# A change to a kernel

A Trainium2 kernel in Tile. Each change is traced through the code before it is run; then its result is given, and at the end why.

## The inputs

From the reference program:

~~~python
D_MODEL = 1024
BATCH = 1
SEQ = 512
DEPTH = 1
MEM_LEN = 256
EPS = 1e-6
GDN_HEADS = 4
GDN_DK = 128
GDN_DV = 128
GDN_CONV = 4
GDN_CHUNK = 64
QK_A = GDN_HEADS * GDN_DK
V_A = GDN_HEADS * GDN_DV
QKV_A = 2 * QK_A + V_A
CONV_CH = 512
CONV_K = 31
XA_HEADS = 4
XA_DH = 128
XA_W = XA_HEADS * XA_DH
N_BRANCH = 3
FFN_DIM = 2816
FFN_CONV = 3
IN_DIM = QKV_A + GDN_HEADS + GDN_HEADS + V_A + 2 * CONV_CH + XA_W + N_BRANCH * D_MODEL
kernel_name = "hybrid_gdn_conformer_xattn_block"
_drawn_inputs = setup_inputs
def setup_inputs(seed: int = 0) -> dict:
    key = jax.random.key(seed)
    ks = jax.random.split(key, 32)
    f32 = jnp.float32
    L = DEPTH
    def nrm(k, shape, fan_in):
        return jax.random.normal(k, shape, f32) * (fan_in ** -0.5)
    def gain(k, shape):
        return 1.0 + 0.02 * jax.random.normal(k, shape, f32)
    def bias(k, shape):
        return 0.02 * jax.random.normal(k, shape, f32)
    dt = jnp.exp(jax.random.uniform(ks[5], (L, GDN_HEADS), f32, math.log(1e-3), math.log(1e-1)))
    return {
        'x': jax.random.normal(ks[0], (BATCH, SEQ, D_MODEL), f32),
        'mem': jax.random.normal(ks[1], (BATCH, MEM_LEN, D_MODEL), f32),
        'norm_mix': gain(ks[2], (L, D_MODEL)),
        'w_in': nrm(ks[3], (L, D_MODEL, IN_DIM), D_MODEL),
        'gdn_conv_w': nrm(ks[4], (L, GDN_CONV, QKV_A), GDN_CONV),
        'gdn_dt_bias': dt + jnp.log(-jnp.expm1(-dt)),
        'gdn_a_log': jnp.log(jax.random.uniform(ks[6], (L, GDN_HEADS), f32, 1.0, 16.0)),
        'gdn_norm': gain(ks[7], (L, GDN_DV)),
        'w_gdn_out': nrm(ks[8], (L, V_A, D_MODEL), V_A),
        'cc_glu_b': bias(ks[9], (L, 2 * CONV_CH)),
        'cc_dw_w': nrm(ks[10], (L, CONV_K, CONV_CH), CONV_K),
        'cc_dw_b': bias(ks[11], (L, CONV_CH)),
        'cc_ln_w': gain(ks[12], (L, CONV_CH)),
        'cc_ln_b': bias(ks[13], (L, CONV_CH)),
        'w_cc_out': nrm(ks[14], (L, CONV_CH, D_MODEL), CONV_CH),
        'mem_norm': gain(ks[15], (L, D_MODEL)),
        'w_mem_kv': nrm(ks[16], (L, D_MODEL, 2 * XA_W), D_MODEL),
        'w_xa_out': nrm(ks[17], (L, XA_W, D_MODEL), XA_W),
        'gate_b': bias(ks[18], (L, N_BRANCH * D_MODEL)),
        'w_o': nrm(ks[19], (L, D_MODEL, D_MODEL), D_MODEL),
        'norm_ffn': gain(ks[20], (L, D_MODEL)),
        'w_up': nrm(ks[21], (L, D_MODEL, 2 * FFN_DIM), D_MODEL),
        'ffn_dw_w': nrm(ks[22], (L, FFN_CONV, FFN_DIM), FFN_CONV),
        'ffn_dw_b': bias(ks[23], (L, FFN_DIM)),
        'w_down': nrm(ks[24], (L, FFN_DIM, D_MODEL), FFN_DIM),
        'norm_final': gain(ks[25], (D_MODEL,)),
    }
def setup_inputs(seed=0):
    import zlib
    import numpy as np
    out = dict(_drawn_inputs(seed))
    spreads = {}
    factors = {'norm_mix': 4.114,
     'gdn_norm': 8.0,
     'cc_glu_b': 32.901,
     'cc_dw_b': 23.786,
     'cc_ln_w': 58.944,
     'cc_ln_b': 64.0,
     'mem_norm': 8.0,
     'gate_b': 8.0,
     'norm_ffn': 13.792,
     'ffn_dw_b': 19.186,
     'norm_final': 7.821}
    for name, (base, spread) in spreads.items():
        noise = np.random.default_rng([zlib.crc32(name.encode()), seed]).standard_normal(out[name].shape)
        drawn = base * np.exp(spread * noise) if base else spread * noise
        out[name] = __import__('jax').numpy.asarray(drawn.astype(out[name].dtype))
    for name, factor in factors.items():
        out[name] = (out[name] * factor).astype(out[name].dtype)
    return out
~~~

## The kernel

This version passes the check below.

~~~python
from collections import deque
from contextlib import ExitStack
import numpy as np
import concourse.bass as bass
import concourse.tile as tile
from concourse import mybir
from concourse._compat import with_exitstack
F32 = mybir.dt.float32
F32R = mybir.dt.float32r
AF = mybir.ActivationFunctionType
ALU = mybir.AluOpType
AX = mybir.AxisListType
P = 128
S = 512
LAG = 2
POOLC = (5, 6)
POOLX = (2, 5)
XQ = 3
XV = 4
KA = 1
PM = 6
PX = 11
PX2 = 2
WARM = 10
NSLOT = 72
D = 1024
KD = D // P
M = 256
H = 4
NT = S // P
F = 2816
NJ = F // P
EPS = 1e-6
SCALE = 128.0 ** -0.5
NEG = -1e30
_VEC = [("nmix", KD), ("nmem", KD), ("gconv", 12 * 4), ("gnorm", 1), ("glub", 8), ("dww", 4 * 31), ("dwb", 4),
        ("lnw", 4), ("lnb", 4), ("gateb", 24), ("nffn", KD), ("fdw", NJ * 3), ("fdb", NJ), ("nfin", KD),
        ("dt", H), ("alog", H), ("wab", KD * 8)]
VOFF, _o = {}, 0
for _n, _w in _VEC:
    VOFF[_n] = (_o, _w)
    _o += _w
NVEC = _o
_CM = [("ident", P), ("cum", P), ("suf", P), ("one", P), ("mid", P), ("neg", P), ("blk", P), ("par", 64), ("sel8", 8), ("sel4", 4), ("fold", 8)]
COFF, _o = {}, 0
for _n, _w in _CM:
    COFF[_n] = (_o, _w)
    _o += _w
NCM = _o
@with_exitstack
def hybrid_kernel(ctx: ExitStack, tc: tile.TileContext, xT, memT, wall, vecs, cms, yT):
    nc = tc.nc
    PS = bass.MemoryType.PSUM
    const = ctx.enter_context(tc.tile_pool(name="const", bufs=1))
    tp = ctx.enter_context(tc.tile_pool(name="tp", bufs=1))
    wraw = ctx.enter_context(tc.tile_pool(name="wraw", bufs=4))
    wsp = ctx.enter_context(tc.tile_pool(name="wsp", bufs=4))
    cp = ctx.enter_context(tc.tile_pool(name="cp", bufs=1))
    dp = ctx.enter_context(tc.tile_pool(name="dp", bufs=1, space=bass.MemoryType.DRAM))
    psm = ctx.enter_context(tc.tile_pool(name="psm", bufs=3, space=PS))
    psg = ctx.enter_context(tc.tile_pool(name="psg", bufs=4, space=PS))
    pss = ctx.enter_context(tc.tile_pool(name="pss", bufs=1, space=PS))
    ctx.enter_context(tc.manual_schedule(engines={mybir.EngineType.PE, mybir.EngineType.SP}))
    uid = [0]
    def nm(p):
        uid[0] += 1
        return f"{p}{uid[0]}"
    slots = deque(range(NSLOT))
    owner = {}
    low = [99]
    def T(shape=(P, S), dt=F32, n="t"):
        i = slots.popleft()
        low[0] = min(low[0], len(slots))
        t = tp.tile(list(shape), dt, name=nm(n), tag=f"slot{i}")
        owner[t.tensor.name] = i
        return t
    def free(*ts):
        for t in ts:
            slots.append(owner.pop(t.tensor.name))
    def C(shape, dt=F32, n="c"):
        return cp.tile(list(shape), dt, name=nm(n))
    def MM():
        return psm.tile([P, S], F32, name=nm("mm"), tag="mm")
    def G(shape=(P, S)):
        return psg.tile(list(shape), F32, name=nm("g"), tag="g")
    def SM(shape):
        return pss.tile(list(shape), F32, name=nm("sm"), tag="sm")
    V, A, G_, PE = nc.vector, nc.scalar, nc.gpsimd, nc.tensor
    def f(t):
        return t.bitcast(F32)
    def sl(t):
        return slice(t * P, (t + 1) * P)
    phases = {}
    def act(ph, out, in_, func, **kw):
        i = A.activation(out, in_, func, **kw)
        for j in phases.get(ph - 1, ()):
            tc.add_manual_dep(i.ins, j.ins.name,
                              mybir.DependencyInfo(mybir.DependencyClass.NoSync, mybir.DependencyReason.DATA),
                              reason="table phase")
        phases.setdefault(ph, []).append(i)
    def MNE(o, i, w):
        V.tensor_scalar(o, i, w, None, op0=ALU.mult)
    def split(src, hi, lo, scale=None, eng=V):
        if scale is None:
            A.copy(hi, src)
            eng.tensor_tensor(lo, src, f(hi), op=ALU.subtract)
        else:
            A.activation(hi, src, AF.Copy, scale=scale)
            V.scalar_tensor_tensor(lo, src, scale, f(hi), op0=ALU.mult, op1=ALU.subtract)
    def run(main, *bgs):
        cnt = [0.0] * len(bgs)
        for _ in main:
            for i, (g, period) in enumerate(bgs):
                cnt[i] += 1
                while cnt[i] >= period:
                    cnt[i] -= period
                    next(g, None)
    def drain(g):
        n = 0
        for _ in g:
            n += 1
        if n: print("drained", n)
    def chain(*gs):
        for g in gs:
            yield from g
    def rr(*gs):
        gs = list(gs)
        while gs:
            for g in list(gs):
                try:
                    next(g)
                    yield
                except StopIteration:
                    gs.remove(g)
    def pause(n):
        for _ in range(n):
            yield
    vec = const.tile([P, NVEC], F32, name="vec")
    cm = const.tile([P, NCM], F32, name="cm")
    mraw = [T((P, 2, M), n="mraw") for _ in range(4)]
    nc.sync.dma_start(vec[:, :2 * KD], vecs[:, :2 * KD])
    def vc(n, i=0, w=1):
        o = VOFF[n][0]
        return vec[:, o + i:o + i + w]
    def cmat(n):
        o, w = COFF[n]
        return cm[:, o:o + w]
    ident = cmat("ident")
    ones = const.tile([P, 1], F32, name="ones")
    V.memset(ones, 1.0)
    mhalf = const.tile([P, 16], F32, name="mhalf")
    G_.memset(mhalf, -0.5)
    warm = T(n="warm")
    V.memset(warm, 1.0)
    act(0, warm[:, :1], ones, AF.Exp)
    ps = G()
    for _ in range(WARM):
        PE.matmul(ps[:, :P], warm[:, P:2 * P], warm[:, :P], start=True, stop=True)
    free(warm)
    chunks = {}
    state = [0]
    AHEAD = 4
    pos = [4 * KD]
    def fetch(upto):
        while state[0] < min(upto, wall.shape[0]):
            c = state[0]
            raw = wraw.tile([P, 8 * P], F32, name=nm("raw"), tag="raw")
            n = 4 * P if c < 2 else 8 * P
            for o in range(0, 8 * P, n):
                nc.sync.dma_start(raw[:, o:o + n], wall[c][:, o:o + n])
            hi = wsp.tile([P, 8 * P], F32R, name=nm("whi"), tag="whi")
            lo = wsp.tile([P, 8 * P], F32R, name=nm("wlo"), tag="wlo")
            for o in range(0, 8 * P, n):
                c_ = slice(o, o + n)
                split(raw[:, c_], hi[:, c_], lo[:, c_], eng=G_ if c in POOLC else V)
            chunks[c] = (hi, lo)
            state[0] += 1
    def wtile(i, n=1):
        fetch(i // 8 + AHEAD)
        hi, lo = chunks[i // 8]
        o = (i % 8) * P
        return hi[:, o:o + n * P], lo[:, o:o + n * P]
    last = [None]
    def proj(ps, xh, xl, at=None):
        n = len(xh)
        for k in range(n):
            hi, lo = wtile(pos[0] if at is None else at + k)
            if at is None:
                pos[0] += 1
            PE.matmul(ps, hi, xh[k], start=(k == 0), stop=False)
            PE.matmul(ps, hi, xl[k], start=False, stop=False)
            last[0] = PE.matmul(ps, lo, xh[k], start=False, stop=(k == n - 1))
            yield
    def paced(ins):
        tc.add_manual_dep(ins.ins, last[0].ins.name,
                          mybir.DependencyInfo(mybir.DependencyClass.NoSync, mybir.DependencyReason.DATA),
                          reason="pace")
    def colsum(ps, sqs, ts):
        for t in ts:
            for i, s in enumerate(sqs):
                PE.matmul(ps[:, t:t + 1], s[:, sl(t)], ones, start=(i == 0), stop=(i == len(sqs) - 1))
    def invroot(dst, src, scale):
        n = dst.shape[1]
        t = C((P, n))
        V.tensor_scalar(t, src, float(scale), EPS, op0=ALU.mult, op1=ALU.add)
        G_.tensor_tensor(dst, t, mhalf[:, :n], op=ALU.pow)
    def bcast(ps, r, nt):
        for t in range(nt):
            PE.matmul(ps[:, sl(t)], r[:, t:t + 1].to_broadcast([P, P]), ident, start=True, stop=True)
    def rows(src, nt, nq, rt):
        hl = C((P, nt, 2 * nq), F32R)
        V.tensor_copy(hl[:, :, :nq], src)
        V.tensor_tensor(hl[:, :, nq:], src, f(hl[:, :, :nq]), op=ALU.subtract)
        yield from pause(1)
        ps = SM((P, S))
        for t in range(nt):
            PE.transpose(ps[:2 * nq, sl(t)], f(hl[:, t]), ident)
        A.copy(rt, ps[:2 * nq, :nt * P])
        yield
    def squares(tiles, add):
        acc = None
        for t in tiles:
            s = T(n="sq")
            A.activation(s, t, AF.Square)
            if acc is not None:
                add.tensor_tensor(s, s, acc, op=ALU.add)
                free(acc)
            acc = s
        return acc
    x = [T(n="x") for _ in range(KD)]
    mn = [T((P, 2, M), n="mn") for _ in range(4)]
    mh = [T((P, 2, M), F32R, n="mh") for _ in range(4)]
    ml = [T((P, 2, M), F32R, n="ml") for _ in range(4)]
    def load_mem(i):
        nc.sync.dma_start(mraw[i], memT[:, 2 * i:2 * i + 2])
        for k in range(2):
            MNE(mn[i][:, k], mraw[i][:, k], vc("nmem", 2 * i + k))
        split(mn[i], mh[i], ml[i])
    load_mem(0)
    fetch(1)
    load_mem(1)
    fetch(2)
    load_mem(2)
    load_mem(3)
    fetch(XV)
    xh = [T(dt=F32R, n="xh") for _ in range(KD)]
    xl = [T(dt=F32R, n="xl") for _ in range(KD)]
    for k in range(KD):
        nc.sync.dma_start(x[k], xT[:, k])
        split(x[k], xh[k], xl[k], vc("nmix", k))
        if k == XQ:
            fetch(5)
    nc.sync.dma_start(cm[:, :P], cms[:, :P])
    fetch(6)
    nc.sync.dma_start(vec[:, 2 * KD:], vecs[:, 2 * KD:])
    nc.sync.dma_start(cm[:, P:], cms[:, P:])
    msq = squares([m.rearrange("p a b -> p (a b)") for m in mraw], G_)
    G_.tensor_tensor(msq[:, :M], msq[:, :M], msq[:, M:], op=ALU.add)
    free(*mraw)
    rm, rx = C((P, 2)), C((P, NT))
    rmb = T((P, M), n="rmb")
    hh, hl = [], []
    def memnorm():
        yield from pause(PM)
        ps = SM((P, 2))
        colsum(ps, [msq], range(2))
        free(msq)
        invroot(rm, ps, 1.0 / D)
        yield from pause(5)
        ps = G((P, M))
        bcast(ps, rm, 2)
        V.tensor_copy(rmb, ps)
        yield
    rxb = T(n="rxb")
    def xnorm():
        xsq = squares(x, V)
        yield from pause(PX)
        ps = SM((P, NT))
        colsum(ps, [xsq], range(NT))
        free(xsq)
        invroot(rx, ps, 1.0 / D)
        yield from pause(PX2)
        ps = G()
        bcast(ps, rx, NT)
        V.tensor_copy(rxb, ps)
        yield
        for k in range(KD):
            t = T(n="h")
            V.scalar_tensor_tensor(t, x[k], vc("nmix", k), rxb, op0=ALU.mult, op1=ALU.mult)
            a, b = T(dt=F32R, n="hh"), T(dt=F32R, n="hl")
            split(t, a, b, eng=G_ if k in POOLX else V)
            free(t, x[k])
            hh.append(a)
            hl.append(b)
            yield
    km = [(T((P, 2, M), F32R, n="kmh"), T((P, 2, M), F32R, n="kml")) for _ in range(2)]
    vm = [(T(dt=F32R, n="vmh"), T(dt=F32R, n="vml")) for _ in range(2)]
    def mem_v():
        vps = [MM(), MM()]
        pos[0] = 4 * KD
        for k in range(KD):
            wh, wl = wtile(4 * k, 4)
            for m in range(2):
                a, b = mh[k // 2][:, k % 2, sl(m)], ml[k // 2][:, k % 2, sl(m)]
                PE.matmul(vps[m], a, wh, start=(k == 0), stop=False)
                PE.matmul(vps[m], a, wl, start=False, stop=False)
                PE.matmul(vps[m], b, wh, start=False, stop=(k == KD - 1))
                yield
        for m in range(2):
            t = T(n="vm")
            A.activation(t, vps[m], AF.Copy, scale=rm[:, m:m + 1])
            split(t, *vm[m], eng=G_)
            free(t)
    def mem_k():
        for h in range(H):
            if h == KA:
                proj_ab()
            ps = MM()
            yield from proj(ps[:, :M], [mh[k // 2][:, k % 2] for k in range(KD)],
                            [ml[k // 2][:, k % 2] for k in range(KD)])
            t = T((P, M), n="km")
            V.tensor_tensor(t, ps[:, :M], rmb, op=ALU.mult)
            split(t, *(a[:, h % 2] for a in km[h // 2]), eng=G_)
            free(t)
        free(rmb, *mn, *mh, *ml)
    wab = [T((P, 4, P), F32R, n="wab") for _ in range(2)]
    for i in range(2):
        wv = vc("wab", 32 * i, 32).rearrange("p (k c) -> p k c", c=8)
        G_.memset(f(wab[i]), 0.0)
        A.copy(wab[i][:, :, :8], wv)
        V.tensor_tensor(wab[i][:, :, 8:16], wv, f(wab[i][:, :, :8]), op=ALU.subtract)
    def C16():
        return C((P, NT, H))
    beta = C16()
    edec = C((P, 3, NT, H))
    eg, ekd, egl = edec[:, 0], edec[:, 1], edec[:, 2]
    dec = [T((P, H, P), n="dec") for _ in range(NT)]
    grow = T((16, S), F32R, n="grow")
    sel8 = const.tile([16, 8], F32R, name="sel8")
    V.tensor_copy(sel8, cmat("sel8")[:16])
    sel4 = const.tile([8, 4], F32R, name="sel4")
    V.tensor_copy(sel4, cmat("sel4")[:8])
    ps_ab = []
    def rep(ap):
        return ap.unsqueeze(1).to_broadcast([P, NT, H])
    def proj_ab():
        ps_ab.append(MM())
        for k in range(KD):
            w = wab[k // 4][:, k % 4]
            PE.matmul(ps_ab[0], w, hh[k], start=(k == 0), stop=False)
            PE.matmul(ps_ab[0], w, hl[k], start=False, stop=(k == KD - 1))
        free(*wab)
    def decay():
        yield from pause(8 * KA)
        abT = T((16, S), n="abT")
        V.tensor_copy(abT, ps_ab[0][:16])
        yield from pause(2)
        ps = SM((P, NT, 8))
        for t in range(NT):
            PE.matmul(ps[:, t], abT[:, sl(t)], cmat("fold")[:16], start=True, stop=True)
        free(abT)
        sa, sb, sc, sd = C16(), C16(), C16(), C16()
        ab = C((P, NT, 8))
        V.tensor_copy(ab, ps)
        ealog = C((P, H))
        act(0, ealog, vc("alog", 0, H), AF.Exp)
        V.tensor_tensor(sa, ab[:, :, :H], rep(vc("dt", 0, H)), op=ALU.add)
        V.scalar_tensor_tensor(sb, sa, -1.0, sa, op0=ALU.mult, op1=ALU.max)
        act(0, sb, sb, AF.Exp, scale=-1.0)
        V.tensor_scalar(sc, sb, 1.0, None, op0=ALU.add)
        V.scalar_tensor_tensor(sb, sc, -1.0, sb, op0=ALU.add, op1=ALU.subtract)
        V.reciprocal(sd, sc)
        V.tensor_tensor(sb, sb, sd, op=ALU.mult)
        act(0, sc, sc, AF.Ln)
        V.tensor_tensor(sc, sc, sb, op=ALU.subtract)
        V.scalar_tensor_tensor(sa, sa, 0.0, sc, op0=ALU.max, op1=ALU.add)
        V.scalar_tensor_tensor(sa, sa, -1.0, rep(ealog), op0=ALU.mult, op1=ALU.mult)
        act(0, beta, ab[:, :, H:], AF.Exp, scale=-1.0)
        V.tensor_scalar(beta, beta, 1.0, None, op0=ALU.add)
        V.reciprocal(beta, beta)
        yield from pause(8)
        ps = SM((P, 4, NT, H))
        for i, n in enumerate(("cum", "suf", "one", "mid")):
            PE.matmul(ps[:, i], cmat(n), sa, start=True, stop=True)
        act(0, edec, ps[:, :3], AF.Exp)
        mg = C((P, NT, 8))
        V.tensor_copy(mg[:, :, :H], ps[:, 3])
        V.tensor_copy(mg[:, :, H:], eg)
        yield from pause(3)
        yield from rows(mg, NT, 8, grow)
        yield from pause(2)
        for h in range(H):
            ps = G()
            PE.matmul(ps, sel8[:, h:h + 1].to_broadcast([16, P]), grow, start=True, stop=True)
            for t in range(NT):
                V.scalar_tensor_tensor(dec[t][:, h], ps[:, sl(t)], mg[:, t, h:h + 1], cmat("neg"),
                                       op0=ALU.subtract, op1=ALU.add)
            yield
        for t in range(NT):
            act(0, dec[t], dec[t], AF.Exp)
    och, ocl = [None] * H, [None] * H
    pps = []
    def scores(hp):
        for t in range(NT):
            ps = G((P, 2, M))
            for i in range(2):
                qh, ql = qc[2 * hp + i]
                kh, kl = km[hp]
                PE.matmul(ps[:, i], qh[:, sl(t)], kh[:, i], start=True, stop=False)
                PE.matmul(ps[:, i], qh[:, sl(t)], kl[:, i], start=False, stop=False)
                PE.matmul(ps[:, i], ql[:, sl(t)], kh[:, i], start=False, stop=True)
            nmx = C((P, 2))
            V.tensor_reduce(nmx, ps, axis=AX.X, op=ALU.max)
            V.tensor_scalar(nmx, nmx, -SCALE, None, op0=ALU.mult)
            e, z = T((P, 2, M), n="e"), C((P, 2))
            for i in range(2):
                act(0, e[:, i], ps[:, i], AF.Exp, scale=SCALE, bias=nmx[:, i:i + 1], accum_out=z[:, i:i + 1])
            V.reciprocal(z, z)
            for i in range(2):
                V.tensor_scalar(e[:, i], e[:, i], z[:, i:i + 1], None, op0=ALU.mult)
            pps.append(e)
            yield
        free(*km[hp], *qc[2 * hp], *qc[2 * hp + 1])
    def mixmem(hp):
        for i in range(2):
            h = 2 * hp + i
            pT = [(T(dt=F32R, n="pTh"), T(dt=F32R, n="pTl")) for _ in range(2)]
            for m in range(2):
                ps = G()
                for t in range(NT):
                    PE.transpose(ps[:, sl(t)], pps[hp * NT + t][:, i, sl(m)], ident)
                split(ps, *pT[m])
                yield
            yield
            ps = G()
            for m in range(2):
                (vh, vl), (ph, pl) = vm[m], pT[m]
                PE.matmul(ps, vh[:, sl(h)], ph, start=(m == 0), stop=False)
                PE.matmul(ps, vh[:, sl(h)], pl, start=False, stop=False)
                PE.matmul(ps, vl[:, sl(h)], ph, start=False, stop=(m == 1))
            och[h], ocl[h] = T(dt=F32R, n="och"), T(dt=F32R, n="ocl")
            split(ps, och[h], ocl[h])
            for a in pT:
                free(*a)
            yield
        free(*pps[hp * NT:(hp + 1) * NT])
        if hp:
            for a in vm:
                free(*a)
    qc = []
    def proj_qc():
        for h in range(H):
            ps = MM()
            yield from proj(ps, xh, xl)
            t = T(n="qc")
            V.tensor_tensor(t, ps, rxb, op=ALU.mult)
            qh, ql = T(dt=F32R, n="qch"), T(dt=F32R, n="qcl")
            split(t, qh, ql, eng=G_)
            free(t)
            qc.append((qh, ql))
        free(*xh, *xl)
    gm, gx = memnorm(), xnorm()
    next(gx)
    run(mem_v(), (gm, 1), (gx, 1))
    run(proj_qc(), (gx, 1))
    drain(gx)
    free(rxb)
    gd = decay()
    run(mem_k(), (gd, 1))
    u, cc = [], []
    def proj_glu(part):
        for c in range(4):
            ps = MM()
            yield from proj(ps, hh, hl)
            t = T(n="u")
            if part == 0:
                A.activation(t, ps, AF.Identity, bias=vc("glub", c))
                u.append(t)
            else:
                act(1, t, ps, AF.Sigmoid, bias=vc("glub", 4 + c))
                V.tensor_tensor(u[c], u[c], t, op=ALU.mult)
                free(t)
    def conv31():
        for c in range(4):
            a = T(n="cc")
            cc.append(a)
            V.tensor_scalar(a, u[c], vc("dww", c * 31 + 30), vc("dwb", c), op0=ALU.mult, op1=ALU.add)
            yield
            for s in range(1, 31):
                paced(V.scalar_tensor_tensor(a[:, s:], u[c][:, :S - s], vc("dww", c * 31 + 30 - s), a[:, s:],
                                             op0=ALU.mult, op1=ALU.add))
                yield
            free(u[c])
    ga = chain(gd, scores(0), scores(1), mixmem(0), mixmem(1))
    run(proj_glu(0), (ga, 1))
    drain(ga)
    run(proj_glu(1))
    def proj_conv(dst, c0):
        for c in range(c0, c0 + 4):
            ps = MM()
            yield from proj(ps, hh, hl)
            t = T(n="qkv")
            A.activation(t, ps, AF.Copy, scale=vc("gconv", c * 4 + 3))
            for s in range(1, 4):
                V.scalar_tensor_tensor(t[:, s:], ps[:, :S - s], vc("gconv", c * 4 + 3 - s), t[:, s:],
                                       op0=ALU.mult, op1=ALU.add)
            act(2, t, t, AF.Silu)
            dst.append(t)
    sz = []
    def proj_z():
        for h in range(H):
            ps = MM()
            yield from proj(ps, hh, hl)
            t = T(n="sz")
            act(2, t, ps, AF.Silu)
            sz.append(t)
    q, k_, v = [], [], []
    rq, rk = C16(), C16()
    kbc, kgc, kdc = C16(), C16(), C16()
    at = [T((P, H, P), n="at") for _ in range(NT)]
    qkm = []
    NB = P // 32
    d_in = dp.tile([NT * H * NB, 32 * P + 32], F32, name="d_in")
    d_out = dp.tile([NT * H * NB, 32, 2, 32], F32, name="d_out")
    tc32 = C((P, NT * H, 2, 32))
    def cb(c16, t):
        return c16[:, t].unsqueeze(2).to_broadcast([P, H, P])
    def l2(r, src):
        ps = SM((P, NT, H))
        for h in range(H):
            s = T(n="sq")
            A.activation(s, src[h], AF.Square)
            for t in range(NT):
                PE.matmul(ps[:, t, h:h + 1], s[:, sl(t)], ones, start=True, stop=True)
            free(s)
            yield
        invroot(r.rearrange("p t h -> p (t h)"), ps.rearrange("p t h -> p (t h)"), 1.0)
    def gdn_k():
        yield from l2(rk, k_)
        V.tensor_tensor(kbc, beta, rk, op=ALU.mult)
        V.tensor_tensor(kgc, kbc, eg, op=ALU.mult)
        V.tensor_tensor(kdc, ekd, rk, op=ALU.mult)
        yield from pause(6)
        krow = T((8, S), F32R, n="krow")
        yield from rows(kbc, NT, H, krow)
        yield from pause(2)
        kb = []
        for h in range(H):
            ps = G()
            PE.matmul(ps, sel4[:, h:h + 1].to_broadcast([8, P]), krow, start=True, stop=True)
            t = T(n="kb")
            V.tensor_tensor(t, k_[h], ps, op=ALU.mult)
            kb.append(t)
            yield
        free(krow)
        wr = d_in.rearrange("(t b) x -> t (b x)", t=NT * H)[:, :P * P].rearrange("t (p i) -> p t i", p=P)
        for t in range(NT):
            G_.tensor_tensor(dec[t], dec[t], cb(rk, t), op=ALU.mult)
            ps = G((P, H, P))
            for h in range(H):
                PE.matmul(ps[:, h], k_[h][:, sl(t)], kb[h][:, sl(t)], start=True, stop=True)
            V.tensor_tensor(at[t], ps, dec[t], op=ALU.mult)
            A.dma_start(wr[:, t * H:(t + 1) * H], at[t])
            yield
        free(*kb)
    def gdn_q():
        yield from l2(rq, q)
        for t in range(NT):
            ps = G((P, H, P))
            for h in range(H):
                PE.matmul(ps[:, h], k_[h][:, sl(t)], q[h][:, sl(t)], start=True, stop=True)
            o = T((P, H, P), n="qkm")
            V.tensor_tensor(o, ps, dec[t], op=ALU.mult)
            free(dec[t])
            qkm.append(o)
            yield
        for h in range(H):
            ps = G()
            PE.matmul(ps, sel8[:, H + h:H + h + 1].to_broadcast([16, P]), grow, start=True, stop=True)
            V.tensor_tensor(q[h], q[h], ps, op=ALU.mult)
            yield
        free(grow)
    def base_inverse():
        n = NT * H * NB
        blk = [T((n, 16, 32), n="blk") for _ in range(2)]
        ti = [T((n, 32, 16), n="ti") for _ in range(2)]
        rd = d_in[:, :32 * P].rearrange("q (j i) -> q j i", j=32)
        for a in range(2):
            A.dma_start(blk[a], rd[:, 16 * a:16 * a + 16, :32])
            G_.memset(ti[a], 0.0)
            G_.memset(ti[a].rearrange("p i c -> p (i c)")[:, 256 * a:256 * a + 256:17], 1.0)
        yield from pause(4)
        tmp = [T((n, S), n="tmp") for _ in range(2)]
        for j in range(31):
            for a, eng in enumerate((G_, V)):
                w, m = min(j + 1 - 16 * a, 16), 31 - j
                if w <= 0:
                    continue
                t = tmp[a][:, :m * w].rearrange("p (i c) -> p i c", c=w)
                eng.tensor_tensor(t, blk[j // 16][:, j % 16, j + 1:].unsqueeze(2).to_broadcast([n, m, w]),
                                  ti[a][:, j, :w].unsqueeze(1).to_broadcast([n, m, w]), op=ALU.mult)
                d = ti[a][:, j + 1:, :w]
                eng.tensor_tensor(d, d, t, op=ALU.subtract)
        free(*tmp, *blk)
        tit = [T((n, 16, 32), n="tit") for _ in range(2)]
        for a in (1, 0):
            V.tensor_copy(tit[a], ti[a].rearrange("p i c -> p c i"))
            A.dma_start(d_out[:, :, 0, 16 * a:16 * a + 16], ti[a])
            A.dma_start(d_out[:, 16 * a:16 * a + 16, 1], tit[a])
        free(*ti, *tit)
        A.dma_start(tc32.rearrange("p t a c -> p t (a c)"),
                    d_out.rearrange("(t b) i a c -> (b i) t (a c)", b=NB))
        yield
    tts, kds, kgs, vbs = [None] * NT, [None] * NT, [None] * NT, [None] * NT
    osq, oz = [], []
    st = [None]
    blkm = cmat("blk").rearrange("p (b c) -> p b c", c=32)
    parm = cmat("par").rearrange("p (b c) -> p b c", c=32)
    def invert(t):
        tc_ = tc32[:, t * H:(t + 1) * H]
        tm, tt_ = T((P, H, 64), n="tm"), T((P, H, P), n="tt")
        tts[t] = tt_
        G_.tensor_tensor(tm.rearrange("p h (b c) -> p h b c", c=32),
                         tc_[:, :, 0].unsqueeze(2).to_broadcast([P, H, 2, 32]),
                         parm.unsqueeze(1).to_broadcast([P, H, 2, 32]), op=ALU.mult)
        G_.tensor_tensor(tt_.rearrange("p h (b c) -> p h b c", c=32),
                         tc_[:, :, 1].unsqueeze(2).to_broadcast([P, H, NB, 32]),
                         blkm.unsqueeze(1).to_broadcast([P, H, NB, 32]), op=ALU.mult)
        lo = [slice(64 * p, 64 * p + 32) for p in range(2)]
        up = [slice(64 * p + 32, 64 * p + 64) for p in range(2)]
        ps = G((P, H, 32))
        for h in range(H):
            for a, b in zip(lo, up):
                PE.matmul(ps[b, h], at[t][a, h, b], tc_[a, h, 0], start=True, stop=True)
        m1 = T((P, H, 32), n="m1")
        for b in up:
            A.copy(m1[b], ps[b])
        yield
        px, py = G((P, H, 32)), G((P, H, 32))
        for h in range(H):
            for a, b in zip(lo, up):
                PE.matmul(px[b, h], tc_[b, h, 1], m1[b, h], start=True, stop=True)
                PE.matmul(py[a, h], m1[b, h], tc_[b, h, 1], start=True, stop=True)
        for a, b in zip(lo, up):
            V.tensor_scalar(tm[b, :, :32], px[b], -1.0, None, op0=ALU.mult)
            A.activation(tt_[a, :, b], py[a], AF.Copy, scale=-1.0)
        free(m1)
        yield
        a, b = slice(0, 64), slice(64, P)
        ps = G((P, H, 64))
        for h in range(H):
            PE.matmul(ps[b, h], at[t][a, h, b], tm[a, h], start=True, stop=True)
        m1 = T((P, H, 64), n="m1")
        A.copy(m1[b], ps[b])
        yield
        ps = G((P, H, 64))
        for h in range(H):
            PE.matmul(ps[a, h], m1[b, h], tt_[b, h, b], start=True, stop=True)
        V.tensor_scalar(tt_[a, :, b], ps[a], -1.0, None, op0=ALU.mult)
        free(tm, at[t], m1)
        yield
    def prep(t):
        ps = G((P, H, P))
        for h in range(H):
            PE.transpose(ps[:, h], k_[h][:, sl(t)], ident)
        if t < NT - 1:
            kds[t] = T((P, H, P), n="kd")
            V.tensor_tensor(kds[t], ps, cb(kdc, t), op=ALU.mult)
        if t:
            kgs[t] = T((P, H, P), n="kg")
            V.tensor_tensor(kgs[t], ps, cb(kgc, t), op=ALU.mult)
        yield
        ps = G((P, H, P))
        for h in range(H):
            PE.transpose(ps[:, h], v[h][:, sl(t)], ident)
        vbs[t] = T((P, H, P), n="vb")
        V.tensor_tensor(vbs[t], ps, cb(beta, t), op=ALU.mult)
        if t == NT - 1:
            free(*k_, *v)
        yield
    def scan(t):
        if t:
            ps = G((P, H, P))
            for h in range(H):
                PE.matmul(ps[:, h], kgs[t][:, h], tts[t][:, h], start=True, stop=True)
            nw = T((P, H, P), n="nw")
            A.activation(nw, ps, AF.Copy, scale=-1.0)
            free(kgs[t])
            yield
        ps = G((P, H, P))
        for h in range(H):
            PE.matmul(ps[:, h], tts[t][:, h], vbs[t][:, h], start=True, stop=(t == 0))
            if t:
                PE.matmul(ps[:, h], nw[:, h], st[0][:, h], start=False, stop=True)
        vn = T((P, H, P), n="vn")
        A.copy(vn, ps)
        free(tts[t], vbs[t])
        if t:
            free(nw)
        yield
        yield
        if t < NT - 1:
            ps = G((P, H, P))
            for h in range(H):
                PE.matmul(ps[:, h], kds[t][:, h], vn[:, h], start=True, stop=True)
            free(kds[t])
            sn = T((P, H, P), n="st")
            if t == 0:
                V.tensor_copy(sn, ps)
            else:
                for h in range(H):
                    V.scalar_tensor_tensor(sn[:, h], st[0][:, h], egl[:, t, h:h + 1], ps[:, h],
                                           op0=ALU.mult, op1=ALU.add)
            yield
        ps = G((P, H, P))
        for h in range(H):
            if t:
                PE.matmul(ps[:, h], st[0][:, h], q[h][:, sl(t)], start=True, stop=False)
            PE.matmul(ps[:, h], vn[:, h], qkm[t][:, h], start=(t == 0), stop=True)
        s = T((P, H, P), n="sq")
        A.activation(s, ps, AF.Square)
        osq.append(s)
        for h in range(H):
            if t == 0:
                oz.append(T(n="oz"))
            V.tensor_tensor(oz[h][:, sl(t)], ps[:, h], sz[h][:, sl(t)], op=ALU.mult)
        free(vn, qkm[t])
        if t:
            free(st[0])
        if t < NT - 1:
            st[0] = sn
        else:
            free(*q, *sz)
        yield
    oah, oal = [], []
    def out_norm():
        ps = SM((P, NT, H))
        for t in range(NT):
            for h in range(H):
                PE.matmul(ps[:, t, h:h + 1], osq[t][:, h], ones, start=True, stop=True)
            free(osq[t])
            if t % 2 == 0:
                yield
        rqs, ro = C16(), C16()
        V.tensor_scalar(rqs, rq, SCALE, None, op0=ALU.mult)
        V.tensor_tensor(ro, ps, rqs, op=ALU.mult)
        V.tensor_tensor(ro, ro, rqs, op=ALU.mult)
        rof = ro.rearrange("p t h -> p (t h)")
        invroot(rof, rof, 1.0 / P)
        V.tensor_tensor(ro, ro, rqs, op=ALU.mult)
        yield from pause(5)
        orow = T((8, S), F32R, n="orow")
        yield from rows(ro, NT, H, orow)
        yield from pause(2)
        for h in range(H):
            ps = G()
            PE.matmul(ps, sel4[:, h:h + 1].to_broadcast([8, P]), orow, start=True, stop=True)
            V.scalar_tensor_tensor(oz[h], oz[h], vc("gnorm"), ps, op0=ALU.mult, op1=ALU.mult)
            a, b = T(dt=F32R, n="oah"), T(dt=F32R, n="oal")
            split(oz[h], a, b)
            free(oz[h])
            oah.append(a)
            oal.append(b)
            yield
        free(orow)
    gc = conv31()
    run(proj_conv(k_, 4), (gc, 3))
    gk = gdn_k()
    run(proj_conv(q, 0), (gk, 1.3), (gc, 4))
    gq = chain(gk, base_inverse(), gdn_q())
    run(proj_conv(v, 8), (gq, 1), (gc, 4))
    gp = chain(gq, prep(0), prep(1))
    run(proj_z(), (chain(pause(8), gp), 2), (gc, 1.5))
    gi = chain(gp, pause(8), rr(invert(0), invert(1)), rr(invert(2), invert(3), chain(scan(0), prep(2), prep(3))),
               scan(1), pause(1), scan(2), pause(1), scan(3), pause(1), out_norm())
    mg_ = [None] * KD
    def branch(br, yh, yl, add):
        sgs = []
        for o in range(KD + LAG):
            if o < KD:
                ps = MM()
                yield from proj(ps, hh, hl)
                sg = T(n="sg")
                act(3, sg, ps, AF.Sigmoid, bias=vc("gateb", br * KD + o))
                sgs.append(sg)
            o -= LAG
            if o >= 0:
                if not yh:
                    raise RuntimeError("branch input")
                sg = sgs[o]
                ps = MM()
                yield from proj(ps, yh, yl)
                V.tensor_tensor(sg, sg, ps, op=ALU.mult)
                if mg_[o] is None:
                    mg_[o] = sg
                else:
                    add.tensor_tensor(mg_[o], mg_[o], sg, op=ALU.add)
                    free(sg)
        free(*yh, *yl)
    run(branch(2, och, ocl, G_), (gi, 1.6), (gc, 1.3))
    uh, ul = [], []
    def addup(ts):
        s = T(n="s")
        V.tensor_tensor(s, ts[0], ts[1], op=ALU.add)
        for t in ts[2:]:
            V.tensor_tensor(s, s, t, op=ALU.add)
        return s
    def lnorm():
        s = addup(cc)
        yield from pause(6)
        ps = SM((P, NT))
        colsum(ps, [s], range(NT))
        free(s)
        mu = C((P, NT))
        V.tensor_scalar(mu, ps, 1.0 / 512, None, op0=ALU.mult)
        yield from pause(2)
        ps = G()
        bcast(ps, mu, NT)
        for c in range(4):
            V.tensor_tensor(cc[c], cc[c], ps, op=ALU.subtract)
        s = squares(cc, V)
        yield from pause(10)
        ps = SM((P, NT))
        colsum(ps, [s], range(NT))
        free(s)
        rl = C((P, NT))
        invroot(rl, ps, 1.0 / 512)
        yield from pause(4)
        ps = G()
        bcast(ps, rl, NT)
        for c in range(4):
            V.tensor_tensor(cc[c], cc[c], ps, op=ALU.mult)
            sg = T(n="sg")
            act(3, sg, cc[c], AF.Sigmoid, scale=vc("lnw", c), bias=vc("lnb", c))
            A.activation(cc[c], cc[c], AF.Identity, scale=vc("lnw", c), bias=vc("lnb", c))
            V.tensor_tensor(cc[c], cc[c], sg, op=ALU.mult)
            a, b = T(dt=F32R, n="uh"), T(dt=F32R, n="ul")
            split(cc[c], a, b)
            free(cc[c], sg)
            uh.append(a)
            ul.append(b)
        yield
    gl = chain(gc, pause(30), lnorm())
    run(branch(0, oah, oal, G_), (gi, 1), (gl, 1))
    run(branch(1, uh, ul, V), (gl, 1))
    drain(gl)
    free(*hh, *hl)
    mgh, mgl = [], []
    for o in range(KD):
        a, b = T(dt=F32R, n="mgh"), T(dt=F32R, n="mgl")
        split(mg_[o], a, b)
        free(mg_[o])
        mgh.append(a)
        mgl.append(b)
    fh, fl, x1 = [], [], []
    fsq = [None]
    def proj_o():
        for o in range(KD):
            t = T(n="x1")
            nc.sync.dma_start(t, xT[:, o])
            ps = MM()
            yield from proj(ps, mgh, mgl)
            V.tensor_tensor(t, t, ps, op=ALU.add)
            x1.append(t)
            a, b = T(dt=F32R, n="fh"), T(dt=F32R, n="fl")
            split(t, a, b, vc("nffn", o))
            fh.append(a)
            fl.append(b)
            s = T(n="sq")
            A.activation(s, t, AF.Square)
            if o == 0:
                fsq[0] = s
            else:
                V.tensor_tensor(fsq[0], fsq[0], s, op=ALU.add)
                free(s)
    run(proj_o())
    free(*mgh, *mgl)
    rf = C((P, NT))
    rfb = T(n="rfb")
    def fnorm():
        yield from pause(5)
        ps = SM((P, NT))
        colsum(ps, fsq, range(NT))
        free(*fsq)
        invroot(rf, ps, 1.0 / D)
        yield from pause(5)
        ps = G()
        bcast(ps, rf, NT)
        V.tensor_copy(rfb, ps)
        yield
    ah, al = [], []
    def ffn_up():
        for j in range(NJ):
            ps = MM()
            yield from proj(ps, fh, fl)
            pv = G()
            gv = proj(pv, fh, fl)
            for _ in range(8 if j == 0 else 1):
                next(gv)
                yield
            g = T(n="fg")
            V.tensor_tensor(g, ps, rfb, op=ALU.mult)
            c = T(n="fc")
            A.activation(c, g, AF.Identity, scale=vc("fdw", 3 * j + 2), bias=vc("fdb", j))
            for s in (1, 2):
                V.scalar_tensor_tensor(c[:, s:], g[:, :S - s], vc("fdw", 3 * j + 2 - s), c[:, s:],
                                       op0=ALU.mult, op1=ALU.add)
            act(4, c, c, AF.Silu)
            free(g)
            G_.tensor_tensor(c, c, rfb, op=ALU.mult)
            yield from gv
            V.tensor_tensor(c, c, pv, op=ALU.mult)
            if j == NJ - 1:
                free(*fh, *fl)
            a, b = T(dt=F32R, n="ah"), T(dt=F32R, n="al")
            split(c, a, b)
            free(c)
            ah.append(a)
            al.append(b)
    gf = fnorm()
    run(ffn_up(), (gf, 1))
    nsq = [None, None]
    HS = S // 2
    def ffn_down():
        for o in range(KD - 1):
            ps = MM()
            yield from proj(ps, ah, al)
            V.tensor_tensor(x1[o], x1[o], ps, op=ALU.add)
            s = T(n="sq")
            A.activation(s, x1[o], AF.Square)
            if o == 0:
                nsq[0] = s
            else:
                V.tensor_tensor(nsq[0], nsq[0], s, op=ALU.add)
                free(s)
            A.activation(x1[o], x1[o], AF.Copy, scale=vc("nfin", o))
    rn = C((P, NT))
    def final_norm(t0, t1):
        c, n = slice(t0 * P, t1 * P), t1 - t0
        ps = SM((P, NT))
        colsum(ps, nsq, range(t0, t1))
        invroot(rn[:, t0:t1], ps[:, t0:t1], 1.0 / D)
        yield from pause(4)
        ps = G((P, n * P))
        bcast(ps, rn[:, t0:t1], n)
        w = 4 // n
        for o in range(0, KD, w):
            y = T((P, w, n * P), n="y")
            for k in range(w):
                if o + k == KD - 1:
                    V.scalar_tensor_tensor(y[:, k], x1[o + k][:, c], vc("nfin", o + k), ps, op0=ALU.mult, op1=ALU.mult)
                else:
                    V.tensor_tensor(y[:, k], x1[o + k][:, c], ps, op=ALU.mult)
            (nc.sync if o // w % 2 else A).dma_start(yT[o:o + w, :, c].rearrange("o p c -> p o c"), y)
        yield
    nsq[1] = T(n="sq")
    def last_tile(t0, t1):
        c, n = slice(t0 * P, t1 * P), (t1 - t0) * P
        ps = MM()
        yield from proj(ps[:, :n], [t[:, c] for t in ah], [t[:, c] for t in al], at=pos[0])
        V.tensor_tensor(x1[KD - 1][:, c], x1[KD - 1][:, c], ps[:, :n], op=ALU.add)
        A.activation(nsq[1][:, c], x1[KD - 1][:, c], AF.Square)
    run(ffn_down())
    run(last_tile(0, 2))
    run(last_tile(2, 4), (chain(pause(4), final_norm(0, 2)), 1))
    drain(final_norm(2, 4))
    print('low', low)
def _tiles(w):
    k, n = w.shape
    return w.reshape(k // P, P, n // P, P).transpose(2, 0, 1, 3).reshape(-1, P, P)
def _cols(v):
    return np.asarray(v).reshape(-1, P).T
def _layout(i):
    g = {n: np.asarray(a) for n, a in i.items()}
    w = g["w_in"][0]
    ab, z, glu, qc, gate = 1536, 1544, 2056, 3080, 3592
    kv = g["w_mem_kv"][0]
    parts = [kv[:, 512:].reshape(KD, P, 4, P).transpose(0, 2, 1, 3).reshape(-1, P, P)]
    parts += [_tiles(w[:, qc:qc + 512]), _tiles(kv[:, :512]), _tiles(w[:, glu:glu + 1024]), _tiles(w[:, 512:1024]),
              _tiles(w[:, :512]), _tiles(w[:, 1024:1536])]
    def mixed(br, wo):
        a = _tiles(w[:, gate + br * D:gate + (br + 1) * D]).reshape(KD, 8, P, P)
        b = _tiles(wo).reshape(KD, 4, P, P)
        seq = []
        for o in range(KD + LAG):
            seq += ([a[o]] if o < KD else []) + ([b[o - LAG]] if o >= LAG else [])
        return np.concatenate(seq)
    parts.append(_tiles(w[:, z:z + 512]))
    parts.append(mixed(2, g["w_xa_out"][0]))
    parts.append(mixed(0, g["w_gdn_out"][0]))
    parts.append(mixed(1, g["w_cc_out"][0]))
    parts.append(_tiles(g["w_o"][0]))
    up = g["w_up"][0]
    a = np.stack([_tiles(up[:, :F]).reshape(NJ, 8, P, P), _tiles(up[:, F:]).reshape(NJ, 8, P, P)], 1)
    parts.append(a.reshape(-1, P, P))
    parts.append(_tiles(g["w_down"][0]))
    wall = np.concatenate(parts)
    wall = wall.reshape(-1, 8, P, P).transpose(0, 2, 1, 3).reshape(-1, P, 8 * P)
    cw = g["gdn_conv_w"][0]
    dw = g["cc_dw_w"][0]
    fw = g["ffn_dw_w"][0]
    def taps(c):
        k, n = c.shape
        return c.reshape(k, n // P, P).transpose(2, 1, 0).reshape(P, -1)
    vec = {"nmix": _cols(g["norm_mix"][0]), "nmem": _cols(g["mem_norm"][0]), "gconv": taps(cw),
           "gnorm": _cols(g["gdn_norm"][0]), "glub": _cols(g["cc_glu_b"][0]), "dww": taps(dw),
           "dwb": _cols(g["cc_dw_b"][0]), "lnw": _cols(g["cc_ln_w"][0]), "lnb": _cols(g["cc_ln_b"][0]),
           "gateb": _cols(g["gate_b"][0]), "nffn": _cols(g["norm_ffn"][0]), "fdw": taps(fw),
           "fdb": _cols(g["ffn_dw_b"][0]), "nfin": _cols(g["norm_final"]),
           "dt": np.broadcast_to(g["gdn_dt_bias"][0], (P, H)), "alog": np.broadcast_to(g["gdn_a_log"][0], (P, H)),
           "wab": w[:, ab:ab + 8].reshape(KD, P, 8).transpose(1, 0, 2).reshape(P, -1)}
    vecs = np.concatenate([vec[n] for n, _ in _VEC], 1)
    r = np.arange(P)
    row, col = r[:, None], r[None, :]
    def sel(n):
        return (row % n == np.arange(n)[None, :]).astype(np.float32)
    c = {"ident": np.eye(P), "cum": row <= col, "suf": row > col, "one": np.ones((P, P)),
         "mid": ((row >= 64) & (row <= col)).astype(np.float32) - ((row < 64) & (row > col)),
         "neg": np.where(col >= row, 0.0, NEG), "blk": row // 32 == col // 32,
         "par": row // 32 % 2 == np.arange(64)[None, :] // 32, "sel8": sel(8), "sel4": sel(4), "fold": sel(8)}
    cms = np.concatenate([np.asarray(c[n], np.float32) for n, _ in _CM], 1)
    xT = g["x"][0].T.reshape(KD, P, S).transpose(1, 0, 2)
    memT = g["mem"][0].T.reshape(KD, P, M).transpose(1, 0, 2)
    return {"xT": xT, "memT": memT, "wall": wall, "vecs": vecs, "cms": cms}
_INS = ["xT", "memT", "wall", "vecs", "cms"]
def kernel(**inputs):
    import concourse.bacc as _bacc
    from concourse.bass_utils import run_bass_kernel_spmd as _run
    nc = _bacc.Bacc("TRN2", target_bir_lowering=False, num_devices=1)
    lay = _layout(inputs)
    arrays, args = {}, []
    for name in _INS:
        a = np.ascontiguousarray(lay[name])
        arrays[name] = a
        args.append(nc.dram_tensor(name, a.shape, mybir.dt.from_np(a.dtype), kind="ExternalInput").ap())
    args.append(nc.dram_tensor("yT", (KD, P, S), F32, kind="ExternalOutput").ap())
    with tile.TileContext(nc, schedule_with_timeline_sim=True) as tc:
        hybrid_kernel(tc, *args)
    r = _run(nc, [arrays], core_ids=[0])
    y = r.results[0]["yT"]
    return np.ascontiguousarray(y.reshape(D, S).T).reshape(1, S, D)
~~~

## The check

Each version is built for the chip and then run in the instruction-level simulator with its race detector on. The run must end, and the outputs must be finite and agree with the reference within bounds. A version can fail by a data race, a semaphore race, a deadlock, NaN or inf, wrong values, a read of memory that it has not written, or a refusal by the build. The simulator fills memory that was never written with NaN and refuses most reads of bytes that still belong to an earlier tile. Tile gives a tile its slot at its first write; tiles of one tag take their slots in the order in which the code first writes them, while other ready work may be reordered; a deadlock over slots is found when the kernel is built.

## Change 1, to the kernel above

~~~diff
--- before.py
+++ after.py
@@ -16,11 +16,11 @@
 POOLC = (5, 6)
 POOLX = (2, 5)
 XQ = 3
-XV = 4
+XV = 3
 KA = 1
-PM = 6
-PX = 11
-PX2 = 2
+PM = 10
+PX = 24
+PX2 = 3
 WARM = 10
 NSLOT = 72
 D = 1024
~~~

### Trace

1. Diff, one hunk of constants.
 - `XV = 4` becomes 3: `fetch(XV)` before the x loads; pool tags raw, whi, wlo (4 slots each), DMA order on `nc.sync`.
 - `PM = 6` becomes 10: the pause in `memnorm` before `colsum`, `invroot(rm...)` and, five pauses later, the write of `rmb`; PSUM tags sm and g.
 - `PX = 11` becomes 24 and `PX2 = 2` becomes 3: the pauses in `xnorm` before `rx` and before `V.tensor_copy(rxb, ps)`; the tiles `rxb`, `hh`, `hl`.

2. XV. Does any weight chunk go missing or stall? `fetch(XV)` now brings chunks 0, 1, 2. The x loop at `if k == XQ: fetch(5)` brings 3 and 4, and `fetch(6)` brings 5. `state[0]` counts up either way, so the order of first writes per tag stays 0,1,2,3,4,5. Chunk 4's raw slot waits only for the split of chunk 0. Its whi/wlo slots wait for the `mem_v` matmuls at k=0 and k=1, since `wtile(4 * k, 4)` puts k=0,1 in chunk 0. Those matmuls need mh/ml of `load_mem` and chunk 0, neither of which depends on chunk 4. The x DMAs k=4..7 sit behind raw 3 and raw 4 on SP, and raw 4 needs only a split that is already issued. Closed: no cycle.

3. PM. Is `rm` written before `mem_v` reads it, and `rmb` before `mem_k`? `mem_v` yields 8 × 2 = 16 times, and `run` advances `gm` once after each yield. Nexts 1 to 10 use up `pause(PM)`. Next 11 emits `colsum(ps, [msq], range(2))` and `invroot(rm, ...)` and takes the first yield of `pause(5)`. Nexts 12 to 15 take the other four. Next 16 emits `bcast(ps, rm, 2)` and `V.tensor_copy(rmb, ps)`. The 16th next falls before `mem_v` resumes to its `scale=rm[:, m:m + 1]`, so rm is written before it is read. `gm` is never advanced again, yet rmb is written on the very last trip: 10 + 5 + 1 = 16. It closes with no slack.

4. PX. When does `xnorm` write `rxb`? `next(gx)` emits `squares(x, V)` and takes yield 1 of 24. `run(mem_v(), (gm, 1), (gx, 1))` adds 16 nexts, 17 in all. `run(proj_qc(), (gx, 1))` makes next 17 + j at its yield j. Nexts 18 to 24 (j = 1..7) finish the pause. Next 25 (j = 8) emits the colsum and `invroot(rx, ...)` and takes the first yield of `pause(PX2)`. Nexts 26 and 27 (j = 9, 10) take the other two. Next 28 (j = 11) emits `bcast(ps, rx, NT)` and `V.tensor_copy(rxb, ps)`.

5. When does `proj_qc` read `rxb`? For h = 0, `yield from proj(ps, xh, xl)` yields 8 times, once per k. After j = 8 the generator resumes, `proj` ends, and `V.tensor_tensor(t, ps, rxb, op=ALU.mult)` is emitted before the yield j = 9. The write comes at j = 11, after h = 1 has begun. So the read precedes the only write of that tile in code order. With the old numbers the write came at next 11 + 2 + 1 = 14, inside `mem_v`, well before j = 1.

6. Could anything else have put data in `rxb`? `rxb = T(n="rxb")` only names a tile. Counting slots from the deque: mraw 0-3, warm 4, x 5-12, mn 13-16, mh 17-20, ml 21-24, xh 25-32, xl 33-40, squares 41-44, rmb 45, rxb 46. Slot 46 has had no earlier tile and no memset reaches it. Could scheduling move the write ahead of the read? Dependencies are traced in code order, so the later copy is a write after a read, and nothing makes the h = 0 product wait for it. The read finds unwritten bytes, or a tile with no slot yet.

7. Remaining places. For h = 1 the product comes after j = 16, past the write at j = 11. The `hh`/`hl` splits run from next 29 (j = 12) to next 36 (j = 19), so `drain(gx)` has nothing left, and `proj_ab` and `proj_glu` read full lists. `xsq` holds its slot longer, one tile of 72. The single sm slot is used by memnorm first and by xnorm afterwards, the same order as before.

8. Weighing. XV and PM close, PM exactly at its limit. PX with PX2 puts the first use of `rxb` three background steps ahead of its write, on every schedule. The forecast is a read of memory that was never written, met at the h = 0 product of `proj_qc`; NaN in the outputs would only follow from that read.

Verdict before the run: it reads memory that it has not written, or goes out of bounds (chance of passing: 2 in 100).

### Result

The version read memory that it had not written, or went out of bounds.

~~~text
RuntimeError: Attempt to read data for sbuf tensor rxb68_248 (id: 76) accessed memory that's uninitialized
~~~

## Trying a fix

Steps 4 and 5 found this fault: the `rxb` tile in the message is read by the h = 0 product at j = 8 and written at j = 11. `PX + PX2 + 1` must not exceed 17 + 8 = 25; `PX = 21` supplies that while `PX2 = 3` stays.

~~~diff
--- before.py
+++ after.py
@@ -20,5 +20,5 @@
 KA = 1
 PM = 10
-PX = 24
+PX = 21
 PX2 = 3
 WARM = 10
~~~

The write of `rxb` now falls at next 21 + 3 + 1 = 25, which `run` makes at j = 8, before `proj_qc` resumes for its first product. The `hh`/`hl` splits end at next 33, well before `proj_ab`. There is no spare step, as with `PM`. Slot use peaks near 70 of 72, and every reused slot waits only for earlier code. A hidden second fault, such as a slot wait, remains a small risk. Chance of passing: 93 in 100.

The patched version passed the check.

The pass confirms that 21 with 3, writing `rxb` in call 25, lets the h = 0 product read written data; the patched version was not run on a chip. It cures the fault by moving the write itself ahead of the read in code order, so that Tile makes the product wait for the copy. It gives up 3 of the 13 steps added to `PX` and leaves no spare step. `PX = 22` with `PX2 = 2` fits the same count but was not run. `XV` and `PM` were not tested alone.

## Why change 1 failed

Deciding rule, from the code: generator order fixes which access is traced first, and a later write cannot feed an earlier read.

The old 11 and 2 put the write in call 14, inside `mem_v`; that protected the kernel before the change.

A chip would be harmed (not run): no wait makes the product follow the copy, so head 0 is scaled by whatever the bytes hold.

The trace in hindsight. Steps 4 and 5 decided it, and both recount right. Step 6's slot 46, never used before, also recounts and agrees with the message.

Step 2 is false in "`fetch(XV)` now brings chunks 0, 1, 2": `fetch(1)` and `fetch(2)` already brought 0 and 1, so it brings only chunk 2. Its conclusion is unaffected.

Step 6 left open "unwritten bytes, or a tile with no slot yet"; the message reports uninitialized memory. `PM` at 16 of 16 in step 3 recounts, and the patched version passes with `PM = 10`.

To carry over. When a pause in an interleaved background generator grows, recount the call that emits each shared tile's write and compare it with the foreground yield after which the tile is first read.
